# A change to a kernel

A Trainium2 kernel in raw Bass. Each change is traced through the code before it is run; then its result is given, and at the end why.

## The inputs

From the reference program:

~~~python
D_MODEL = 1024
BATCH = 1
SEQ = 1024
DEPTH = 1
D_MIX = D_MODEL
D_CONV = D_MIX // 2
CONV_GROUPS = 8
D_GLA = D_MIX - D_CONV
GLA_HEADS = 4
HEAD_V = D_GLA // GLA_HEADS
HEAD_K = HEAD_V // 2
D_GLA_K = GLA_HEADS * HEAD_K
GATE_RANK = 16
GATE_NORMALIZER = 16.0
CHUNK = 64
D_FF = 2816
CONV_WIDTH = 3
EPS = 1e-6
SPLIT_SIZES = (D_CONV, D_CONV, D_CONV,
               D_GLA_K, D_GLA_K, D_GLA, D_GLA,
               GATE_RANK, GATE_RANK)
D_IN = sum(SPLIT_SIZES)
N_MIXERS = 2
RMS_EPS = 1e-6
MLA_HEADS = 8
QK_NOPE_DIM = 128
QK_ROPE_DIM = 64
V_HEAD_DIM = 128
Q_LORA_RANK = 384
KV_LORA_RANK = 256
ROPE_THETA = 10000.0
Q_BLOCK = 128
MLA_WIDTH = MLA_HEADS * V_HEAD_DIM
MLA_QK_DIM = QK_NOPE_DIM + QK_ROPE_DIM
MLA_IN_WIDTH = Q_LORA_RANK + KV_LORA_RANK + QK_ROPE_DIM + MLA_WIDTH
HYENA_WIDTH = D_MODEL
HYENA_ORDER = 2
SHORT_CONV = 3
POS_EMB_DIM = 33
POS_BANDS = (POS_EMB_DIM - 1) // 2
FILTER_HIDDEN = 64
N_DIRS = 2
DECAY_TARGET = 1e-2
FAST_DECAY_PCT = 0.3
def setup_inputs(seed=0):
    out = dict(first_inputs(seed))
    for name, value in second_inputs(seed + 1).items():
        if name != "x":
            out[name + "_2"] = value
    return out
def setup_inputs(seed=0):
    import zlib
    import numpy as np
    out = dict(_drawn_inputs(seed))
    spreads = {}
    factors = {'gate_bias_fwd': 4.613,
     'gate_bias_bwd': 4.299,
     'l0_norm_2': 8.0,
     'l0_q_norm_2': 8.0,
     'l0_kv_norm_2': 8.0,
     'final_norm_2': 5.9}
    for name, (base, spread) in spreads.items():
        noise = np.random.default_rng([zlib.crc32(name.encode()), seed]).standard_normal(out[name].shape)
        drawn = base * np.exp(spread * noise) if base else spread * noise
        out[name] = jnp.asarray(drawn.astype(out[name].dtype))
    for name, factor in factors.items():
        out[name] = (out[name] * factor).astype(out[name].dtype)
    return out
~~~

## The kernel

This version passes the check below. Parts that the changes do not touch are left out, as marked.

~~~python
from contextlib import ExitStack
import concourse.bass as bass
from concourse import mybir
ACT = mybir.ActivationFunctionType
ALU = mybir.AluOpType
AX = mybir.AxisListType
F32 = mybir.dt.float32
F32R = mybir.dt.float32r
U8 = mybir.dt.uint8
P = 128
T = 1024
HT = 512
D = 1024
KT = D // P
TT = T // P
# ... lines 16 to 20 left out
DMA = 16
EPS = 1e-6
MH = 8
ROPE = 64
# ... lines 25 to 29 left out
STG = 2
U_CONV = 13
U_OUT = 25
U_FF = U_OUT + 16
SP = 5
NS = FT - SP
U_SW = U_FF + 2 * SP
U_DOWN = U_SW + 7 * NS
DK = FT // 2
DOWNS = 7 * DK
U_L0 = U_DOWN + DOWNS
# ... lines 41 to 44 left out
BY_ACT = (1, 2, 3, *range(U_OUT + 2, U_L0 + 4), *range(U_L0 + 5, U_L0 + 14))
# ... lines 46 to 53 left out
SW_TAKEN = [(q + back, part) for q in range(SP, FT + 1) for back, part in ((-1, "C22"), (-1, "C12"), (0, "C11"))
            if SP <= q + back < FT]
SW_TAKEN[0:2] = [(SP, "C22"), (SP, "C11")]
# ... lines 57 to 63 stand in the diff
E_CONV = U_CONV
E_OUT = U_OUT
E_L0 = E_OUT + 2 * KT
# ... lines 67 to 76 left out
def block_kernel(nc, xT, w_units, cols, w_gate, cos_t, sin_t, ident_t, mask_t, outT):
    ctx = ExitStack()
    with ctx:
# ... lines 80 to 83 left out
        def over(*tensors):
            with ExitStack() as s:
                return [s.enter_context(nc.sbuf_tensor(*t)) for t in tensors]
        mix = nc.dram_tensor("mix", (12 * P, T), F32, kind="Internal").ap()
        resid1 = nc.dram_tensor("resid1", (KT, P, T), F32, kind="Internal").ap()
        resid2 = nc.dram_tensor("resid2", (KT, P, T), F32, kind="Internal").ap()
# ... lines 90 to 111 left out
        yo, = over(("yo", [P, KT, T], F32))
# ... lines 113 to 122 left out
        pth, ptl, vh, vl, pp = over(
            ("pth", [P, TT, HT], F32R), ("ptl", [P, TT, HT], F32R), ("vh", [P, TT, 2 * P], F32R),
            ("vl", [P, TT, 2 * P], F32R), ("pp", [P, 4, T], F32))
        y3, res = over(("y3", [P, KT, T], F32), ("res", [P, KT, T], F32))
        sb("region2", [P, 16 * T])
        yah, yal, cum, m01, lr, wg = over(
            ("yah", [P, 4, T], F32R), ("yal", [P, 4, T], F32R), ("cum", [P, HEADS, T], F32),
            ("m01", [P, T], F32), ("lr", [P, T], F32), ("wg", [P, HEADS, P], F32))
        spill, _y, sgo, _z, spv, scf, scb = over(
            ("spill", [P, 3, T], F32), ("pad3", [P, 4, T], F32), ("sgo", [P, T], F32), ("pad4", [P, HEADS, T], F32),
            ("spv", [P, NCH, P], F32), ("scf", [P, HT], F32), ("scb", [P, HT], F32))
        _i, rks, rkw = over(("pad15", [P, 4, T], F32), ("rks", [P, KT, 32], F32), ("rkw", [P, KT, 32], F32))
        _w, xr = over(("pad5", [P, 12, T], F32), ("xr", [P, 2, T], F32))
        uu, t3h, t3l, t4l, t1h, t1l, cc = over(
            ("uu", [P, 2, T], F32), ("t3h", [P, 4, HT], F32R), ("t3l", [P, 4, HT], F32R), ("t4l", [P, 4, HT], F32R),
# ... lines 138 to 143 stand in the diff
        kph, kpl, cost, sint, cl, cq, acc = over(
            ("kph", [P, T], F32R), ("kpl", [P, T], F32R), ("cost", [P, T], F32), ("sint", [P, T], F32),
            ("cl", [P, CT, T], F32R), ("cq", [P, CT, T], F32), ("acc", [P, T], F32))
        _a, _b, knh, knl, rope, qpb = over(
            ("pad6", [P, 4, T], F32), ("pad7", [P, CT, T], F32), ("knh", [P, 2, T], F32R),
# ... lines 149 to 155 left out
        def bank(n):
            return psum[:, n, :]
        def slot(n):
            return psum[:, 2 * n:2 * n + 2, :].rearrange("p a b -> p (a b)")
        def in_slot(n):
            return wh[:, n], wl[:, n]
        EXTRA = ((wx[:, 0], wx[:, 1]), (wx[:, 2], wx[:, 3]))
# ... lines 163 to 167 left out
        SW_PLACES = {"P1": half_slot(2 * SP - 1, 0), "P2": half_slot(2 * SP - 1, 1),
                     "P6": half_slot(2 * SP, 0), "P5": half_slot(2 * SP, 1),
                     "P7": half_slot(2 * SP + 1, 0), "P4": half_slot(2 * SP + 1, 1), "P3": (sw3[:, 0:4], sw3[:, 4:8])}
        T0, T1 = slice(0, HT), slice(HT, T)
# ... lines 172 to 205 left out
        def product_unit(q, kind):
            return U_SW + SW_UNITS.index((q, kind))
        def product_done(q, kind):
            return U_SW + SW_ORDER.index((q, kind)) + 1
        def taken_after(q, part):
            return 2 * SP + SW_TAKEN.index((q, part)) + 1
        def snapped_after(q, n):
            return 3 * (q - SP) + n + 1
        def snap_place(q, n):
            return (root[:, T0], (root[:, T1], rstd[:, T0])[(q - SP) % 2], rstd[:, T1])[n]
        def made(name, piece):
            return 2 * SW_MADE.index(name) + piece + 1
# ... lines 218 to 223 stand in the diff
        def pair_stage(q, s):
            return wstage[:, (U_SW + s) % STG]
        def pair_staged(q, s):
            n = U_SW + 2 * (q - SP) + s
            return w_loaded[n % STG], DMA * (n // STG + 1)
# ... lines 229 to 232 left out
        def ring(u):
            return (u - U_L0 + 1) % RING
        def place(u):
            if u < U_OUT:
                return in_slot(u % RING)
            if u < U_FF + 5:
                return OUT_PLACES[u - U_OUT]
            if u < U_SW:
                return in_slot((u - U_FF + 2) % RING)
            if u < U_DOWN:
                return SW_PLACES[SW_UNITS[u - U_SW][1]]
# ... lines 244 to 250 stand in the diff
                return None
            if U_OUT + 3 <= u < U_OUT + 7:
                return U_OUT
            if u == U_OUT + 7:
                return U_OUT + 1
            if u in (U_OUT + 8, U_OUT + 9):
                return u - 6
            if u in (U_OUT + 10, U_OUT + 11):
                return U_OUT + 1
            if U_OUT + 12 <= u < U_FF + 5:
                return u - DEEP + 1
            if U_FF + 5 <= u < U_FF + 8:
                return u - 3
            if U_SW <= u < U_DOWN:
# ... lines 265 to 268 left out
            if U_DOWN <= u < U_DOWN + 4:
                return product_done(FT - 1, ("P1", "P6", "P5", "P2")[u - U_DOWN])
# ... lines 271 to 277 stand in the diff
        def dram_unit(u):
            return u if u < U_OUT + KT else u - KT if u < U_SW else u - KT - 5 * NS - (DOWNS - FT)
        def down_unit(p):
            return w_units[U_DOWN - KT - 5 * NS + p]
        def left_dram(s):
# ... lines 283 to 288 stand in the diff
            if k < CT:
                return ch[:, PART[k], :], cl[:, PART[k], :]
# ... lines 291 to 293 left out
        def last_out(m, half):
            return bank(7) if m == half == 0 else slot(m % 3)[:, half * HT:half * HT + HT]
# ... lines 296 to 316 left out
        w_loaded = [sem(f"w_loaded{i}") for i in range(STG)]
        w_high, w_split, w_act = sem("w_high"), sem("w_split"), sem("w_act")
        unit_done = sem("unit_done")
        col_in, const_in, tile_in = sem("col_in"), sem("const_in"), [sem(f"tile_in{k}") for k in range(KT)]
        ones_set, m01_set, pad_set = sem("ones_set"), sem("m01_set"), sem("pad_set")
        mask_set = sem("mask_set")
        h_hi, h_lo, sq_ready, sq_used = sem("h_hi"), sem("h_lo"), sem("sq_ready"), sem("sq_used")
        root_ready, rstd_ready, evac = sem("root_ready"), sem("rstd_ready"), sem("evac")
# ... lines 325 to 340 left out
        xr_in = [[sem(f"xr_in{k}{half}") for half in range(2)] for k in range(2)]
        res_scaled, res_ready, res_out = sem("res_scaled"), sem("res_ready"), sem("res_out")
        sw_sum, sw_hi, sw_lo, sw_snap = sem("sw_sum"), sem("sw_hi"), sem("sw_lo"), sem("sw_snap")
        w_sum, val_taken, halves_done = sem("w_sum"), sem("val_taken"), sem("halves_done")
        up_evac, tap_sum, act_silu, a_mul = sem("up_evac"), sem("tap_sum"), sem("act_silu"), sem("a_mul")
# ... lines 346 to 351 stand in the diff
        y_even, y_odd = sem("y_even"), sem("y_odd")
        rope_in, rope_part, kp_sum, kp_hi, kp_lo = sem("rope_in"), sem("rope_part"), sem("kp_sum"), sem("kp_hi"), sem("kp_lo")
# ... lines 354 to 359 left out
        s_inv, p_ready, t_done, pt_hi, pt_lo = sem("s_inv"), sem("p_ready"), sem("t_done"), sem("pt_hi"), sem("pt_lo")
# ... lines 361 to 370 left out
        def wait(eng, s, v):
            if not isinstance(v, int) or v > 0:
                eng.wait_ge(s, v)
        PIECES = (
# ... lines 375 to 381 left out
        AHEAD = ("K0", "K1", "N0", "R0")
        FIRST = ("R0", "N0", "K0", "K1")
        PAIR = len(PIECES[0]) + len(PIECES[1])
        def order_of(pair, par):
            return OPENING if isinstance(pair, int) and pair == par == 0 else PIECES[par]
        def pieces(pair, par, step, place, last):
            base, found = pair * PAIR + (len(AHEAD) + len(PIECES[0]) * par), []
            order = order_of(pair, par)
            for j, (at, where, kind, bk) in enumerate(order):
                if (at, where) == (step, place) and not (last and par and kind in AHEAD):
                    before = max((k + 1 for k in range(j) if order[k][3] == bk), default=bk - 7)
# ... lines 393 to 400 left out
        def _(sync):
            def load(u, s, reuse):
                if reuse is not None:
                    sync.wait_ge(w_split, reuse)
                sync.dma_start(wstage[:, s], w_units[dram_unit(u)]).then_inc(w_loaded[s], DMA)
            load(1, 1, None)
            for b in range(0, KT, 4):
                sync.dma_start(wstage[:, 0, b:b + 4], w_units[dram_unit(2)][:, b:b + 4]).then_inc(w_loaded[0], DMA)
            for k in range(4, KT):
                sync.dma_start(xin[:, k, :], xT[k]).then_inc(tile_in[k], DMA)
            sync.dma_start(rks[:, :, :], w_units[0][:, :, 0:32]).then_inc(rank_in, DMA)
# ... lines 412 to 414 left out
            def load_unit(u):
                load(u, loads(u) % STG, u - STG + 1)
            def load_pair(q):
                sync.wait_ge(w_split, U_SW if q == SP else product_unit(q - 1, "P4") + 1)
                for s in range(2):
                    n = U_SW + 2 * (q - SP) + s
                    sync.dma_start(pair_stage(q, s), w_units[n - KT]).then_inc(w_loaded[n % STG], DMA)
# ... lines 422 to 453 left out
            for h in range(HEADS):
# ... lines 455 to 460 left out
                load_unit(U_CONV + 3 * h + 4)
                load_unit(U_CONV + 3 * h + 5)
                if h + 1 < HEADS:
                    load_q(h + 1)
                load_unit(U_CONV + 3 * h + 6)
# ... lines 466 to 477 stand in the diff
                else:
                    sync.wait_ge(w_split, U_DOWN + s - 4 + 1)
# ... lines 480 to 493 left out
            def load_right(i):
# ... lines 495 to 497 left out
                if n == 0:
                    sync.wait_ge(unit_done, product_done(FT - 1, "P6") if p < 8 else U_DOWN)
                elif n == 1:
                    sync.wait_ge(unit_done, U_DOWN)
# ... lines 502 to 507 left out
                else:
                    sync.wait_ge(unit_done, product_done(FT - 1, "P5") if p < 8 else product_done(FT - 1, "P2"))
# ... lines 510 to 519 stand in the diff
                load_unit(u)
            for q in range(SP, FT):
                load_pair(q)
                if SUMS <= q < SUMS + DK:
                    load_blocks(q - SUMS)
                if SUMS < q <= SUMS + DK:
                    store_sums(q - SUMS - 1)
            load_right(0)
            load_right(1)
            for s in range(DOWNS):
                load_left(s)
                if s + 2 < DK:
# ... lines 532 to 542 stand in the diff
                for k in ((0, 1, 2, 3, 4, 5, 6, 7), (3, 0, 4, 1, 5, 2, 6, 7))[part]:
                    sync.wait_ge(*finished(part, k))
                    sync.dma_start(outT[k, :, PARTS[part]], y3[:, k, PARTS[part]]).then_inc(out_half, DMA)
# ... lines 546 to 550 left out
        def _(pool):
# ... lines 552 to 561 left out
            def split_one(u):
                high, low = place(u)
                if u not in BY_ACT:
# ... lines 565 to 569 left out
                    pool.wait_ge(w_high, u - (u > U_L0 + 4) - sum(v < u for v in BY_ACT))
                else:
                    pool.wait_ge(w_act, BY_ACT.index(u) + 1)
                pool.tensor_tensor(low, stage(u), high.bitcast(F32), ALU.subtract).then_inc(w_split, 1)
            def key_differences(h):
# ... lines 575 to 579 left out
                for rows, last, signal in ((slice(0, CH), CH - 1, to_first), (slice(CH, P), 0, to_last)):
                    pool.tensor_tensor(ko3[rows], c3[rows, :, last:last + 1].to_broadcast([CH, NCH, CH]),
                                       c3[rows], ALU.subtract).then_inc(signal, 1)
# ... lines 583 to 617 left out
            for h in range(HEADS - 1):
                pool.wait_ge(yb_hi, h + 1)
                pool.tensor_tensor(ybl[:, h, :], cum[:, h, :], ybh[:, h, :].bitcast(F32),
                                   ALU.subtract).then_inc(yb_lo, 1)
            for u in range(U_OUT + 3, U_FF + 4):
# ... lines 623 to 630 stand in the diff
            pool.wait_ge(unit_done, U_DOWN)
            pool.tensor_tensor(kw[:, :, :], stage(U_L0 + 4)[:, :, 0:ROPE],
                               col[:, C_L0:C_L0 + KT].unsqueeze(2).to_broadcast([P, KT, ROPE]), ALU.mult).then_inc(w_split, 1)
            pool.wait_ge(h_lo, 5 * KT)
            for u in range(U_L0 + 5, NU):
                split_one(u)
            for part in (1, 2):
                t = PARTS[part]
                pool.wait_ge(rstd_ready, 5 + part)
# ... lines 640 to 643 left out
        def _(pe):
# ... lines 645 to 656 left out
            def first_units():
                for k in range(KT):
                    pe.wait_ge(h_hi, k + 1)
                    for u in (1, 2):
                        if k == 0:
                            pe.wait_ge(w_split, u)
# ... lines 663 to 783 left out
            for c in range(12):
                for k in range(KT):
# ... lines 786 to 788 left out
                    if k == 0:
                        pe.wait_ge(w_split, U_CONV + c + 1)
# ... lines 791 to 797 left out
            def out_half(half, m, ks):
                t = slice(half * HT, half * HT + HT)
                high, low = place(U_OUT + half * KT + m)
                if ks[0] == 0:
                    pe.wait_ge(w_split, U_OUT + half * KT + m + 1)
# ... lines 803 to 828 left out
            def next_layer(n, base, places, emptied, after, sum_bank):
                pe.wait_ge(*emptied(sum_bank))
# ... lines 831 to 837 stand in the diff
                    for k in range(KT):
                        if n == 1 and j == 0:
# ... lines 840 to 851 left out
                for k in range(KT):
                    pe.wait_ge(h_lo, KT + halves_before(n, 1) + k + 1)
# ... lines 854 to 866 left out
            def ff_unit(j, count):
                pe.wait_ge(w_split, count + (U_FF + 1))
                pe.wait_ge(up_evac, count - 3)
                unit(slot(j % 4), (j + 2) % RING, H)
            def fifth_unit(base, rooted, emptied):
                pe.wait_ge(w_split, base + 5)
# ... lines 873 to 880 left out
            for half in range(2):
                for j in (2 * SP - 2, 2 * SP - 1):
                    if not half:
                        pe.wait_ge(w_split, U_FF + j + 1)
# ... lines 885 to 889 left out
                mm.then_inc(halves_done, 1) if not half else None
            def product(q, kind):
                first, second, third = 4 * (q % 2), 4 * (q % 2) + 1, 4 * (q % 2) + 2
                pe.wait_ge(w_split, product_unit(q, kind) + 1)
# ... lines 894 to 904 left out
                high, low = SW_PLACES[kind]
# ... lines 906 to 927 left out
            def down(s):
                f, p = divmod(s, DK)
                high, low = left_place(s)
# ... lines 931 to 992 left out
            for j in range(5, len(L0_SLOTS)):
# ... lines 994 to 998 left out
                pe.wait_ge(w_split, U_L0 + j + 1)
# ... lines 1000 to 1003 left out
                if j in (8, 9):
# ... lines 1005 to 1009 left out
                    sums(slot(3), (c_total, root[:, :])[j - 8]).then_inc(csum_done, 1)
            def scores(pair, par, n):
                c = pair * 16 + (8 * par + n)
                g, q = n // 4, slice(n % 4 * P, n % 4 * P + P)
                wait(pe, s_exp, c - 1)
# ... lines 1015 to 1021 left out
                elif n % 4 == 0:
                    wait(pe, piece_out, pair * PAIR + (len(AHEAD) + len(PIECES[0]) * par + (1 if par else 2) * g))
                    pe.wait_ge(qp_lo, pair * 4 + (2 * g + par + 1))
                for half in range(2):
# ... lines 1026 to 1028 left out
                    for m, (a, b) in enumerate(((qnh, knh[:, par]), (qnh, knl[:, par]), (qnl, knh[:, par]),
                                                ((qps, qpb)[par], kph), ((qps, qpb)[par], kpl))):
                        mm = pe.matmul(slot(n % 2)[:, t], a[:, g, q], b[:, t], start=m == 0, stop=m == 4)
                        if (half, m) == (0, 0) and (n == unit_last(pair, par) or (n == 6 and par == 0)):
                            mm.then_inc(unit_done, 1)
                mm.then_inc(s_done, 1)
            def unit_last(pair, par):
                return 4 if isinstance(pair, int) and pair == par == 0 else 3
# ... lines 1037 to 1048 stand in the diff
                for k in range(TT):
                    for m, (w, x) in enumerate(((vh, pth), (vh, ptl), (vl, pth))):
                        mm = pe.matmul(bank(6), w[:, k, e], x[:, k, :], start=k == 0 and m == 0,
                                       stop=k == TT - 1 and m == 2)
# ... lines 1053 to 1061 left out
            def head_pair(pair, first, last):
                for par in range(2):
                    for n in range(8):
                        scores(pair, par, n)
                        before = (pair, 0) if par else (pair - 1, 1)
# ... lines 1067 to 1078 left out
                        if last and (par, n) in FILL_AT:
                            k = FILL_AT.index((par, n))
                            if k == 0:
                                pe.wait_ge(w_split, U_LAST + 1)
# ... lines 1083 to 1089 left out
            def first_heads(m, ks):
                pe.wait_ge(w_split, U_LAST + m + 1)
# ... lines 1092 to 1110 left out
            for m in range(2, KT - 2):
                pe.wait_ge(w_split, U_LAST + m + 1)
# ... lines 1113 to 1134 left out
            for part in range(3):
                t = PARTS[part]
                for m in (KT - 2, KT - 1):
                    if part == 0:
                        pe.wait_ge(w_split, U_LAST + m + 1)
# ... lines 1140 to 1154 left out
        def _(act):
            act.dma_start(col[:, :], cols).then_inc(col_in, DMA)
            for k in range(4):
                act.dma_start(xin[:, k, :], xT[k]).then_inc(tile_in[k], DMA)
            def high_and_square(src, gain, k, t, used, meanwhile=None):
                act.activation(hh[:, k, t], src, ACT.Copy, scale=col[:, gain + k:gain + k + 1]).then_inc(h_hi, 1)
                if meanwhile is not None:
                    weight_high(meanwhile)
# ... lines 1163 to 1173 stand in the diff
                act.wait_ge(half_sum, count)
                take_root(root[:, half * HT:half * HT + HT], bank(n), D, 0, half_root)
            weight_high(1)
# ... lines 1177 to 1180 left out
            weight_high(3)
            act.wait_ge(norm_sum, 1)
            act.wait_ge(ones_set, 1)
            take_root(root[:, :], slot(0), D, 0, root_ready)
            def gate_logs(g):
# ... lines 1186 to 1189 left out
                else:
                    act.wait_ge(rstd_ready, 1)
# ... lines 1192 to 1230 left out
            def conv_high(j):
                act.wait_ge(conv_sum, j * 3 + 3)
                act.activation(yah[:, j, :], conv[:, :], ACT.Copy).then_inc(ya_hi, 1)
# ... lines 1234 to 1451 left out
            for q in range(SP + 1, FT):
# ... lines 1453 to 1460 left out
                early = q < SP + 3
# ... lines 1462 to 1494 left out
            def phase_done(f, m):
                act.wait_ge(*((down_done, 3 * f + m + 1) if m < 3 else (unit_done, U_DOWN + DK * (f + 1))))
            def taken(f, m):
                to = (m, T1) if f == 0 else (4 + m, T0) if f == 1 else (m, T0) if f == 2 else (4 + m, T1)
                phase_done(f, m)
                act.activation(yo[:, to[0], to[1]], bank(down_bank(f, m)), ACT.Copy).then_inc(y_even, 1)
            def squared(half, m):
# ... lines 1502 to 1510 left out
                act.activation(sq[:, m % 2, t] if m else root[:, t], yo[:, m, t], ACT.Square).then_inc(fsq_ready, 1)
            def residual_moved(k):
                residual_tile(2, 0, k, C_L0)
                act.dma_start(resid2[k, :, T0], yo[:, k, T0]).then_inc(res_out, DMA)
                if k + 2 < KT:
                    act.dma_start(xr[:, k % 2, T0], resid1[k + 2, :, T0]).then_inc(xr_in[k % 2][0], DMA)
            for s in range(7, DOWNS):
# ... lines 1518 to 1522 left out
                if s == 2 * DK:
                    act.wait_ge(res_out, 2 * KT * DMA)
                    for j in range(2):
                        act.wait_ge(act_out[j], FT // 2 * DMA)
                    first_residuals(resid1)
# ... lines 1528 to 1532 left out
                if s == 5 * DK + 5:
                    squared(0, 6)
                    squared(0, 7)
# ... lines 1536 to 1557 stand in the diff
            act.dma_start(sint[:, :], sin_t).then_inc(rope_in, DMA)
            for k in range(KT):
                residual_tile(2, 1, k, C_L0)
            norm_root(2, 1, 0)
            weight_high(U_L0 + 5)
            for n in range(CT):
# ... lines 1564 to 1567 left out
                if n >= 2:
                    weight_high(U_L0 + 4 + n)
# ... lines 1570 to 1576 left out
            act.activation(kph[:, :], yo[:, 1, :], ACT.Copy).then_inc(kp_hi, 1)
# ... lines 1578 to 1580 left out
            for n in range(2):
# ... lines 1582 to 1584 left out
                for k in (range(QT), range(QT, CT))[n]:
                    act.wait_ge(c_norm, k + 1)
                    if k == 0:
                        act.wait_ge(res_out, 4 * KT * DMA)
                    act.activation(ch[:, k, :], c_tile(k), ACT.Copy).then_inc(c_hi, 1)
# ... lines 1590 to 1594 left out
            def piece(number, kind, bk, out_before, pair, par):
                if kind[0] == "R":
                    g = int(kind[1])
                    act.wait_ge(qp_sum, pair * 2 + (3 if kind in AHEAD else 2))
                    for q in (qps, qpb):
                        act.activation(q[:, g, :], rope[:, 0, :], ACT.Copy).then_inc(qp_hi, 1)
# ... lines 1601 to 1609 left out
                act.activation(out, bank(bk), ACT.Copy).then_inc(piece_hi, 1)
# ... lines 1611 to 1643 left out
            def head_pair(pair, first, last):
                for par in range(2):
                    before = (pair, 0) if par else (pair - 1, 1)
# ... lines 1647 to 1724 left out
        def _(dve):
# ... lines 1726 to 1833 left out
            def states(h):
# ... lines 1835 to 1837 left out
                for n in range(NCH - 1):
                    for way, rows, c, to in ((0, slice(0, CH), n, n + 1),
# ... lines 1840 to 1842 left out
                        dve.scalar_tensor_tensor(spv[rows, to, :], spv[rows, c, :],
                                                 dec[rows, h % 2, c:c + 1], chunk_kv(c)[rows, :], ALU.mult,
                                                 ALU.add).then_inc(state_step, 1)
# ... lines 1846 to 1873 left out
            dve.tensor_tensor(ybl[:, HEADS - 1, :], cum[:, HEADS - 1, :], f32(ybh[:, HEADS - 1, :]),
                              ALU.subtract).then_inc(yb_last, 1)
            def add_squares(out, src, m, signal, count):
                if m == 0:
                    dve.tensor_copy(out, src).then_inc(signal, 1)
                else:
                    dve.wait_ge(signal, count)
                    dve.tensor_tensor(out, out, src, ALU.add).then_inc(signal, 1)
            def out_added(half, m):
# ... lines 1883 to 1886 left out
                dve.tensor_tensor(root[:, t], root[:, t], sq[:, m % 2, t], ALU.add).then_inc(acc_step, 1)
            def residual_tile(n, half, k, post, gain):
                t = slice(half * HT, half * HT + HT)
                before = halves_before(n, half)
                low = lambda k: low_of(yo[:, k, t], gain, k, t, KT + before + k + 1)
                if k == 0:
                    dve.wait_ge(half_rstd, 2 * n - 1 + half)
                dve.scalar_tensor_tensor(yo[:, k, t], yo[:, k, t], col[:, post + k:post + k + 1],
                                         rstd[:, t], ALU.mult, ALU.mult).then_inc(res_scaled, 1)
# ... lines 1896 to 1903 stand in the diff
                    dve.tensor_tensor(root[:, t], root[:, t], sq[:, k % 2, t], ALU.add).then_inc(sq_used, 1)
                if k > 1:
                    squares(k - 1)
                if k == KT - 1:
                    low(k)
                    squares(k)
            def norm_inverse(n, half):
                t = slice(half * HT, half * HT + HT)
                dve.wait_ge(root_ready, 2 * n + half)
                dve.reciprocal(rstd[:, t], root[:, t]).then_inc(rstd_ready, 1)
# ... lines 1914 to 1932 left out
            def half_scaled(out, half, signal):
                t = slice(half * HT, half * HT + HT)
                dve.tensor_tensor(out[:, t], bank(half), rstd[:, t], ALU.mult).then_inc(signal, 1)
# ... lines 1936 to 1938 left out
            dve.wait_ge(rstd_ready, 3)
            dve.wait_ge(res_out, 2 * KT * DMA)
            def ff_parts(p):
                return cc[:, 0, :], cc[:, 1 + p % 2, :]
            def projected(p, s):
                dve.wait_ge(unit_done, U_FF + 2 * p + s + 1)
# ... lines 1945 to 1948 left out
            def taps(p, s, nth):
# ... lines 1950 to 1952 left out
                for n in (0, 2):
# ... lines 1954 to 1956 left out
                    dve.scalar_tensor_tensor(part[:, to], uu[:, 1 - s, of], tap(n), part[:, to], ALU.mult,
                                             ALU.add).then_inc(tap_sum, 1)
# ... lines 1959 to 1998 left out
            def block_sums(i):
                low, high = sum_set(i)
# ... lines 2001 to 2007 left out
            def left_low(s):
                high, low = left_place(s)
# ... lines 2010 to 2085 left out
            for q in range(SP + 1, FT):
# ... lines 2087 to 2103 left out
                early = q < SP + 3
# ... lines 2105 to 2127 left out
            def phase_done(f, m):
                dve.wait_ge(*((down_done, 3 * f + m + 1) if m < 3 else (unit_done, U_DOWN + DK * (f + 1))))
            def joined(f, m):
                k, t, before = {3: (m, T0, 8 + m), 4: (4 + m, T0, 4 + m), 5: (m, T1, m)}[f]
                phase_done(f, m)
                dve.wait_ge(y_even, before + 1)
                dve.tensor_tensor(yo[:, k, t], yo[:, k, t], bank(down_bank(f, m)), ALU.add).then_inc(y_odd, 1)
            def added(half, m):
                t = slice(half * HT, half * HT + HT)
                dve.wait_ge(fsq_ready, half * KT + m + 1)
                if m > 1:
                    dve.wait_ge(acc_step, (KT - 1) * (2 + half) + m - 1)
                dve.tensor_tensor(root[:, t], root[:, t], sq[:, m % 2, t], ALU.add).then_inc(acc_step, 1)
# ... lines 2141 to 2146 stand in the diff
                if f == 4 and p in (8, 9, 10):
                    added(0, p - 7)
# ... lines 2149 to 2159 left out
                if s in HALF_AT:
                    residual_tile(2, 0, HALF_AT.index(s), C_FPOST, C_L0)
# ... lines 2162 to 2166 left out
            dve.tensor_copy(yo[:, 5, T1], bank(down_bank(6, 1))).then_inc(y_odd, 1)
            phase_done(6, 3)
            dve.wait_ge(y_even, 13)
# ... lines 2170 to 2179 stand in the diff
            dve.wait_ge(rstd_ready, 5)
            def rotate(src, cosv, sinv, out, tmp, parts, count, signal, mid):
# ... lines 2182 to 2185 left out
                dve.tensor_tensor(out, out, tmp, ALU.add).then_inc(signal, 1)
            dve.wait_ge(unit_done, U_L0 + 1)
            dve.wait_ge(half_tile, 2)
            half_scaled(acc[:, :], 1, evac)
            def key_taken():
                q = ROPE // 2
                dve.wait_ge(res_out, 4 * KT * DMA)
                dve.wait_ge(unit_done, U_L0 + CT)
# ... lines 2194 to 2200 left out
            for n in range(CT):
                if n == CT - 1:
                    key_taken()
                if n:
                    dve.wait_ge(unit_done, U_L0 + (n + 1 if n < CT - 1 else CT + 1))
# ... lines 2206 to 2210 left out
                else:
                    dve.wait_ge(cacc_step, n)
                    dve.tensor_tensor(total, total, sq[:, n % 2, :], ALU.add).then_inc(cacc_step, 1)
            def gate_tile(m):
                dve.wait_ge(unit_done, U_L0 + 7 + m)
# ... lines 2216 to 2226 left out
            dve.tensor_tensor(kpl[:, :], yo[:, 1, :], f32(kph[:, :]), ALU.subtract).then_inc(kp_lo, 1)
            dve.wait_ge(kp_lo, 1)
            for n in range(2):
# ... lines 2230 to 2237 left out
                for k in tiles:
                    dve.wait_ge(c_hi, k + 1)
                    dve.tensor_tensor(cl[:, k, :], c_tile(k), f32(ch[:, k, :]), ALU.subtract).then_inc(c_lo, 1)
# ... lines 2241 to 2244 left out
            def low(dst, src, high_, count, wait, signal):
                dve.wait_ge(wait, count)
                dve.tensor_tensor(dst, src, f32(high_), ALU.subtract).then_inc(signal, 1)
# ... lines 2248 to 2255 left out
            def one_low(q, half, high, highs, lows):
                dve.wait_ge(qp_hi, high)
                for a, b in zip(highs, lows):
                    low = dve.tensor_tensor(q[b:b + 32, half, :], rope[a:a + 32, 0, :], f32(q[a:a + 32, half, :]),
                                            ALU.subtract)
                low.then_inc(qp_lo, 1)
# ... lines 2262 to 2283 left out
            def maxima(pair, par, n):
                c = pair * 16 + (8 * par + n)
                dve.wait_ge(s_done, c + 1)
                dve.reduce_max(stat[:, n % 4, 0:1], slot(n % 2), AX.X).then_inc(s_max, 1)
# ... lines 2288 to 2290 left out
            def inverse_sum(pair, par, n):
                c = pair * 16 + (8 * par + n)
                dve.wait_ge(s_exp, c + 1)
# ... lines 2294 to 2301 stand in the diff
                wait(dve, head_out[g], pair * (2 * DMA) + DMA * par)
                t = slice(g * HT, g * HT + HT)
                dve.tensor_tensor(root[:, t], bank(6), rstd[:, t], ALU.mult).then_inc(og_ready, 1)
            def head_pair(pair, first, last):
                for par in range(2):
                    before = (pair, 0) if par else (pair - 1, 1)
# ... lines 2308 to 2347 left out
            for m in range(KT - 2):
                dve.wait_ge(unit_done, U_LAST + m + 1)
                dve.wait_ge(*residual_in(m))
                if m:
                    dve.tensor_tensor(y3[:, m, :], slot(m % 3), res[:, m, :], ALU.add).then_inc(evac, 1)
                else:
                    dve.tensor_tensor(y3[:, 0, 0:HT], last_out(0, 0), res[:, 0, 0:HT], ALU.add)
                    dve.tensor_tensor(y3[:, 0, HT:T], last_out(0, 1), res[:, 0, HT:T], ALU.add).then_inc(evac, 1)
# ... lines 2356 to 2500 left out
~~~

## The check

Each version is built for the chip and then run in the instruction-level simulator with its race detector on. The run must end, and the outputs must be finite and agree with the reference within bounds. A version can fail by a data race, a semaphore race, a deadlock, NaN or inf, wrong values, a read of memory that it has not written, or a refusal by the build. The simulator fills memory that was never written with NaN and refuses most reads of bytes that still belong to an earlier tile.

## Change 1, to the kernel above

~~~diff
--- before.py
+++ after.py
@@ -57,7 +57,7 @@
 SW_MADE = ("T1", "T3", "B11", "B21", "T2", "T4", "B22")
 SW_RIGHT = {"P1": "B11", "P2": "B21", "P3": "B22", "P4": "T4", "P5": "T1", "P6": "T2", "P7": "T3"}
 LEFT_AT = ((0, 0), (1, 0), (1, 1), (0, 1))
-SUMS = SP + 3
+SUMS = SP + 5
 HALF_AT = tuple(5 * DK + n for n in (9, 10, 12, 13, 15, 16, 18, 19))
 PART = (3, 4, 0, 1, 2)
 L0_SLOTS = (0, 1, 2, 3, 0, 1, 2, 3, 0, 1, 2, 3, 0, 1)
@@ -138,6 +138,7 @@
             ("t1h", [P, 4, HT], F32R), ("t1l", [P, 4, HT], F32R), ("cc", [P, 3, T], F32))
         _g, t3f, t4f, _h, t1f = over(("pad13", [P, 4, T], F32), ("t3f", [P, 4, HT], F32), ("t4f", [P, 4, HT], F32),
                                      ("pad14", [P, 2, T], F32), ("t1f", [P, 4, HT], F32))
+        early, = over(("early", [P, 2, 8, P], F32R))
         _j, late = over(("pad16", [P, 8, T], F32), ("late", [P, 8, HT], F32))
         _x, wx = over(("pad8", [P, 8, T], F32), ("wx", [P, 4, 8, P], F32R))
         kw, = over(("kw", [P, KT, ROPE], F32))
@@ -218,6 +219,8 @@
         def loads(u):
             return u if u < U_SW else u - 5 * NS - DOWNS
         def stage(u):
+            if u == U_L0:
+                return t4f[:, 2:4, :].rearrange("p a (b c) -> p (a b) c", c=P)
             return wstage[:, loads(u) % STG]
         def staged(u):
             return w_loaded[loads(u) % STG], DMA * (loads(u) // STG + 1)
@@ -244,7 +247,7 @@
             if u < U_L0:
                 return left_place(u - U_DOWN)
             if u < U_L0 + 4:
-                return (EXTRA[0], EXTRA[1], in_slot(2), in_slot(1))[u - U_L0]
+                return ((early[:, 0], early[:, 1]), EXTRA[1], in_slot(2), in_slot(1))[u - U_L0]
             return in_slot(ring(u))
         def place_free(u):
             if u <= RING:
@@ -271,7 +274,7 @@
             if U_DOWN <= u < U_L0:
                 return u - 3
             if U_L0 <= u < U_L0 + 4:
-                return (U_DOWN + 6 * DK, U_DOWN + 6 * DK, U_DOWN, U_L0 - 2)[u - U_L0]
+                return (None, U_DOWN + 6 * DK, U_DOWN, U_L0 - 2)[u - U_L0]
             if u in (U_L0 + 5, U_L0 + 6, U_L0 + 7):
                 return U_L0 + (0, 4, 3)[u - U_L0 - 5]
             return u - RING + 1
@@ -283,6 +286,10 @@
             f, p = divmod(s, DK)
             part, upper = ((0, 0), (1, 1), (0, 0), (0, 1), (1, 0), (0, 1), (1, 1))[f]
             return (down_unit if f in (0, 5, 6) else down_sums.__getitem__)(DK * upper + p)[:, 4 * part:4 * part + 4]
+        def residual_place(half, k):
+            return xr[:, k % 2, T1 if half and k // 2 % 2 == 0 else T0]
+        def residual_loaded(n, half, k):
+            return xr_in[k % 2][half], DMA * (4 * (n - 1) + k // 2 + 1)
         def halves_before(n, half):
             return 2 * KT * (n - 1) + KT * half
         def head_parts(k):
@@ -346,6 +353,7 @@
         act_out = [sem(f"act_out{j}") for j in range(2)]
         a_hi, a_lo, down_done = sem("a_hi"), sem("a_lo"), sem("down_done")
         sums_made = sem("sums_made")
+        early_high, early_low = pad_set, halves_done
         left_in, sums_in, sums_out = (q_in, k_in, v_in, const_in), spilled[0], spilled[1]
         def left_loaded(s):
             return left_in[s % 4], DMA * ((2 * HEADS, 2 * HEADS, HEADS, 3)[s % 4] + s // 4 + 1)
@@ -466,12 +474,16 @@
                 if h + 1 < HEADS:
                     load_v(h + 1)
             load_unit(U_OUT + 4)
-            def move_residual(n, half, k, source, dest):
-                t = slice(half * HT, half * HT + HT)
-                sync.wait_ge(res_ready, halves_before(n, half) + k + 1)
-                sync.dma_start(dest[k, :, t], yo[:, k, t]).then_inc(res_out, DMA)
-                if k + 2 < KT:
-                    sync.dma_start(xr[:, k % 2, t], source[k + 2, :, t]).then_inc(xr_in[k % 2][half], DMA)
+            def more_residuals(n, source):
+                sync.wait_ge(res_ready, halves_before(n, 1))
+                for k in (2, 3):
+                    sync.dma_start(residual_place(1, k), source[k, :, T1]).then_inc(xr_in[k % 2][1], DMA)
+            def move_residual(n, k, source, dest):
+                sync.wait_ge(res_ready, halves_before(n, 1) + k + 1)
+                sync.dma_start(dest[k, :, T1], yo[:, k, T1]).then_inc(res_out, DMA)
+                if k + 4 < KT:
+                    sync.wait_ge(*residual_loaded(n, 1, k + 2))
+                    sync.dma_start(residual_place(1, k + 4), source[k + 4, :, T1]).then_inc(xr_in[k % 2][1], DMA)
             def load_left(s):
                 if s < 4:
                     sync.wait_ge(w_split, product_unit(FT - 1, "P4") + 1)
@@ -510,10 +522,12 @@
                 source, half = ((p, 1), (p, 0), (DK + p, 0), (DK + p, 1))[n]
                 sync.dma_start((right_x, right_z, right_w, right_y)[n][p], acts[source, :, half * HT:half * HT + HT])\
                     .then_inc(tile_in[i % DEEP], DMA)
-            for u in range(U_OUT + 5, U_FF + 6):
+            for u in range(U_OUT + 5, U_FF + 5):
                 load_unit(u)
+            more_residuals(1, xT)
+            load_unit(U_FF + 5)
             for k in range(KT):
-                move_residual(1, 1, k, xT, resid1)
+                move_residual(1, k, xT, resid1)
                 if k == 3:
                     load_unit(U_FF + 6)
             for u in range(U_FF + 7, U_SW):
@@ -532,11 +546,18 @@
                     load_right(s + 2)
                 if 5 <= s < 5 + 3 * DK:
                     load_right(DK + s - 5)
-            load(U_L0, loads(U_L0) % STG, U_L0 - 2)
-            for u in range(U_L0 + 1, U_L0 + 7):
+                if s == 4 * DK + 9:
+                    sync.wait_ge(sw_sum, KT + 4 + 4 * DK)
+                    sync.dma_start(stage(U_L0), w_units[dram_unit(U_L0)]).then_inc(w_loaded[loads(U_L0) % STG], DMA)
+            load_unit(U_L0 + 1)
+            load(U_L0 + 2, loads(U_L0 + 2) % STG, U_L0)
+            more_residuals(2, resid1)
+            for u in range(U_L0 + 3, U_L0 + 6):
                 load_unit(u)
             for k in range(KT):
-                move_residual(2, 1, k, resid1, resid2)
+                move_residual(2, k, resid1, resid2)
+                if k == 1:
+                    load_unit(U_L0 + 6)
             for u in range(U_L0 + 7, NU):
                 load_unit(u)
             for part in range(2):
@@ -623,8 +644,8 @@
                 split_one(u)
             pool.wait_ge(half_root, 2)
             split_one(U_FF + 4)
-            pool.wait_ge(w_split, U_L0)
-            for u in range(U_L0, U_L0 + 4):
+            pool.wait_ge(w_split, U_L0 + 2)
+            for u in range(U_L0 + 2, U_L0 + 4):
                 split_one(u)
             pool.wait_ge(half_root, 4)
             pool.wait_ge(*staged(U_L0 + 4))
@@ -831,7 +852,7 @@
                 if n == 2:
                     norm_sum_half(n, 0, sum_bank)
                 for j in range(4):
-                    pe.wait_ge(w_split, base + j + 1)
+                    pe.wait_ge(*((early_low, 2) if n == 2 and j == 0 else (w_split, base + j + 1)))
                     pe.wait_ge(*emptied(2 * j))
                     if n == 2 and j == 3:
                         pe.wait_ge(root_ready, 2 * n)
@@ -1037,12 +1058,14 @@
             def turn(pair, par, n):
                 c = pair * 16 + (8 * par + n)
                 pe.wait_ge(p_ready, c + 1)
-                wait(pe, pt_lo, c)
+                before = pair * 32 + 2 * (8 * par + n)
                 for k in range(TT):
+                    if k in (0, TT // 2):
+                        wait(pe, pt_lo, before - (k == 0))
                     mm = pe.transpose(slot(2)[:, k * P:(k + 1) * P], pp[:, n % 4, k * P:(k + 1) * P], idn[:, :])
                 mm.then_inc(t_done, 1)
             def weigh(pair, par, g, out_before):
-                pe.wait_ge(pt_lo, pair * 16 + (8 * par + 4 * g + 4))
+                pe.wait_ge(pt_lo, pair * 32 + 2 * (8 * par + 4 * g + 4))
                 pe.wait_ge(piece_out, out_before)
                 wait(pe, og_ready, pair * 4 + (2 * par + g))
                 e = slice(par * P, par * P + P)
@@ -1163,11 +1186,11 @@
                 if k >= 3:
                     act.wait_ge(sq_used, used + k - 2)
                 act.activation(sq[:, k % 2, t] if k else root[:, t], src, ACT.Square).then_inc(sq_ready, 1)
-            def weight_high(u):
+            def weight_high(u, signal=None, by=1):
                 act.wait_ge(*staged(u))
                 if place_free(u) is not None:
                     act.wait_ge(unit_done, place_free(u))
-                act.activation(place(u)[0], stage(u), ACT.Copy).then_inc(w_act, 1)
+                act.activation(place(u)[0], stage(u), ACT.Copy).then_inc(signal or w_act, by)
             def take_root(out, src, count, eps, signal):
                 act.activation(out, src, ACT.Sqrt, bias=epsc[:, eps:eps + 1], scale=1.0 / count).then_inc(signal, 1)
             def half_roots(half, n, count):
@@ -1536,22 +1559,23 @@
                     taken(4, 3)
                 if s == 5 * DK + 7:
                     half_roots(0, KT - 1, 3)
+                if s == 5 * DK:
+                    weight_high(U_L0, early_high)
                 for k in range(KT):
                     if s == min(HALF_AT[k] + 1, HALF_AT[-1]):
                         residual_moved(k)
             for m in range(4):
                 squared(1, m)
-            for j in range(2):
-                weight_high(U_L0 + j)
             taken(6, 0)
             squared(1, 4)
             taken(6, 2)
             squared(1, 5)
+            weight_high(U_L0 + 1, w_act, 2)
             squared(1, 6)
             squared(1, 7)
-            weight_high(U_L0 + 2)
             norm_root(2, 0, 6)
             half_roots(1, 7, 4)
+            weight_high(U_L0 + 2)
             weight_high(U_L0 + 3)
             act.wait_ge(unit_done, U_L0)
             act.dma_start(cost[:, :], cos_t).then_inc(rope_in, DMA)
@@ -1896,8 +1920,8 @@
                 if k:
                     low(k - 1)
                 dve.wait_ge(res_scaled, before + k + 1)
-                dve.wait_ge(xr_in[k % 2][half], DMA * (4 * (n - 1) + k // 2 + 1))
-                dve.tensor_tensor(yo[:, k, t], yo[:, k, t], xr[:, k % 2, t], ALU.add).then_inc(res_ready, 1)
+                dve.wait_ge(*residual_loaded(n, half, k))
+                dve.tensor_tensor(yo[:, k, t], yo[:, k, t], residual_place(half, k), ALU.add).then_inc(res_ready, 1)
                 def squares(k):
                     dve.wait_ge(sq_ready, KT + before + k + 1)
                     dve.wait_ge(sq_used, (KT - 1) * (2 * n - 1 + half) + k - 1)
@@ -2141,6 +2165,9 @@
             for s in range(7, DOWNS):
                 a_low(s)
                 f, p = divmod(s, DK)
+                if s == 5 * DK + 1:
+                    dve.wait_ge(early_high, 2)
+                    dve.tensor_tensor(place(U_L0)[1], stage(U_L0), f32(place(U_L0)[0]), ALU.subtract).then_inc(early_low, 1)
                 if f == 4 and p in (4, 5):
                     for m in ((0, 1), (2, 3))[p - 4]:
                         joined(3, m)
@@ -2170,10 +2197,12 @@
             dve.tensor_tensor(yo[:, 7, T1], yo[:, 7, T1], bank(down_bank(6, 3)), ALU.add).then_inc(y_odd, 1)
             for m in range(4, KT):
                 added(1, m)
-            norm_inverse(2, 0)
+            dve.wait_ge(w_act, BY_ACT.index(U_L0 + 1) + 1)
+            dve.tensor_tensor(place(U_L0 + 1)[1], stage(U_L0 + 1), f32(place(U_L0 + 1)[0]), ALU.subtract).then_inc(w_split, 2)
             half_inverse(1, 4)
             for k in range(KT):
                 residual_tile(2, 1, k, C_FPOST, C_L0)
+            norm_inverse(2, 0)
             dve.wait_ge(half_done, 2)
             half_scaled(acc[:, :], 0, half_tile)
             norm_inverse(2, 1)
@@ -2294,8 +2323,10 @@
                 dve.reciprocal(stat[:, n % 4, 3:4], stat[:, n % 4, 2:3]).then_inc(s_inv, 1)
             def turned(pair, par, n):
                 q = slice(n % 4 * P, n % 4 * P + P)
-                low(ptl[:, :, q], slot(2).rearrange("p (k q) -> p k q", k=TT), pth[:, :, q],
-                    pair * 16 + (8 * par + n + 1), pt_hi, pt_lo)
+                for half in range(2):
+                    k = slice(TT // 2 * half, TT // 2 * half + TT // 2)
+                    low(ptl[:, k, q], bank(4 + half).rearrange("p (k q) -> p k q", k=TT // 2), pth[:, k, q],
+                        pair * 16 + (8 * par + n + 1), pt_hi, pt_lo)
             def gated(pair, par, g):
                 dve.wait_ge(pv_done, pair * 4 + (2 * par + g + 1))
                 dve.wait_ge(gate_in[g], pair * (2 * DMA) + DMA * (par + 1))
~~~

### Trace

1. Hunks in order.
- `SUMS` 8 → 10: block loads and stores.
- New overlay `early` [P,2,8,P], F32R.
- `stage(U_L0)` moves to `t4f[:, 2:4]`.
- `place(U_L0)` moves from `EXTRA[0]` to `early`.
- `place_free(U_L0)` becomes None.
- `residual_place` and `residual_loaded`: xr halves and `xr_in`.
- `early_high, early_low = pad_set, halves_done`.
- `more_residuals` and `move_residual`: sync queue, `res_ready`, `xr_in`.
- Sync load order around U_FF+5 and U_L0..U_L0+6.
- Pool splits only U_L0+2 and U_L0+3.
- PE waits `early_low` for j=0 of n=2.
- `turn`/`weigh`/`turned`: `pt_lo` counts double.
- `weight_high` gains a signal and a step; ACT order changes.
- DVE makes the lows of U_L0 and U_L0+1; `norm_inverse(2, 0)` moves.

2. `SUMS`. FT=22, DK=11, q runs 5..21. Loads happen for q=10..20 (i=0..10) and stores for q=11..21 (i=0..10). All eleven are stored inside the loop, so this closes.

3. Counters of the new split. ACT gives `early_high` one increment for U_L0 and raises `w_act` by 2 at U_L0+1, so `BY_ACT.index(U_L0 + 1) + 1` is reached. DVE raises `w_split` by 2, from U_L0 to U_L0+2, and Pool waits for exactly that. `halves_done` has one PE increment in the printed lines, so 2 is reached with DVE's. `pad_set` needs one earlier increment, in an unprinted line. No stall appears here.

4. Staging. Sync loads U_L0 at s=53 into 7T..8T; ACT reads it at s=55 and DVE at s=56. U_L0+2 is loaded once `w_split` is at least U_L0. DVE reaches that only after the low at s=56, which follows ACT's wait on `staged(U_L0)`, so the two increments of one `w_loaded` are ordered. U_L0+3 waits for U_L0+2 and U_L0+4 for U_L0+3. These orders hold.

5. Probability transposes. Chunk c makes two `pt_lo` increments. `turn` waits 2c-1 for the first bank and 2c for the second; `turned` reads `bank(4)`, then `bank(5)`, which are the halves of `slot(2)`. `weigh` waits 2(c+1) at the group's last chunk. For n=0 the waits are at most 0 and are skipped. The counts match.

6. Residual tiles. Half 1 uses T1 for k=0,1,4,5 and T0 for 2,3,6,7. `more_residuals` waits `res_ready` 8 (n=1) or 24 (n=2), so DVE has finished all half-0 reads of T0. `resid1` was stored before DVE passed `res_out` 2*KT*DMA, which precedes `res_ready` 24. Data order holds. Is the load of k=2 ordered after the load of k=0, both on `xr_in[0][1]`? `res_ready` 8 directly proves the half-0 loads. The Trainium skill (DMA: Bandwidth & Descriptors) warns that two DMAs in flight on one semaphore can meet a wait with mixed increments. `first_residuals` is unprinted, so this stays a possible fault.

7. Layout of `early`. `over` closes its stack, so every `over` after region2 in the printed run starts at the same base. Then `uu` is 0..2T, `t3h` 2T..4T, `t4f` 6T..8T and `wx` 8T..12T. `early` has 2*8*128 = 2048 elements, so it is 0..2T. `kw`, `over(("kw", [P, KT, ROPE], F32))`, has 512 elements: 0..512. So `kw` lies on `early[:, 0, 0:4, :]`, the high part of U_L0 for k=0..3. Before the change U_L0 lived in `wx[:, 0]` at 8T, clear of `kw`.

8. Is `uu` finished when `early` is written? ACT writes at s=55, deep in the down phase, after the product loops and phase waits on `unit_done`. That use is past.

9. Who writes `kw`, and when? Pool runs `pool.wait_ge(half_root, 4)`, `pool.wait_ge(*staged(U_L0 + 4))`, `pool.wait_ge(unit_done, U_DOWN)`, then `pool.tensor_tensor(kw[:, :, :], ...)`. `unit_done` U_DOWN only says the products ended.

10. What does `half_root` 4 prove? ACT's `half_roots(1, 7, 4)` takes the root of the down output's second half. It stands before `for k in range(KT): residual_tile(2, 1, k, C_L0)`. DVE likewise runs `half_inverse(1, 4)` and only then `residual_tile(2, 1, k, ...)`. So `half_root` 4 precedes every half-1 `hh` tile of layer 2.

11. What does `staged(U_L0 + 4)` prove? Its load waits `w_split` U_L0+3, which is Pool's low of U_L0+2. Pool's two splits need ACT highs with `place_free` U_DOWN and U_L0-2. The preceding `more_residuals(2, resid1)` needs `res_ready` 24, all of half 0. None of this requires `unit_done` U_L0+1 or any half-1 `h_lo`. Pool's `pool.wait_ge(h_lo, 5 * KT)` comes after the `kw` write.

12. When does PE read `early`? `next_layer` does half 0 for j=0..3, then `for k in range(KT): pe.wait_ge(h_lo, KT + halves_before(n, 1) + k + 1)`. With n=2 that is 33..40, the half-1 tiles. U_L0's weights serve this half too; the inner matmul lines are unprinted, but the layer's units cover both halves, and `place(U_L0)` is where its weights were made. At k=0 PE needs `early[:, 0, 0]` after `h_lo` 33, which follows `half_root` 4, DVE's reciprocal and the residual tiles. Pool may write `kw` from `half_root` 4 on. Nothing orders that write behind these reads; PE's later wait for the fifth weight is in the other direction.

13. Could data dependence save it? `kw` reads only the stage of U_L0+4 and `col`, neither derived from unit U_L0. The write is therefore free to land before PE's second half, and if so wrong weights would also be multiplied. The hazard survives.

14. Other new operands: DVE and ACT access `early` and `t4f` in SBUF, which is legal, and partition starts are 0. Later users `kph` (0..T), `cost` (2T..) and `cl` (4T..9T) come after their own waits; `cost` does not touch `early`.

15. Weighing. The `kw` write against PE's half-1 reads of `early[:, 0, 0:4]` has no ordering wait on any schedule. The shared `xr_in` semaphore is a second, possible fault resting on an unprinted helper. The forecast is a reported data race.

Verdict before the run: it fails with a data race (chance of passing: 9 in 100).

### Result

The version failed with a data race.

~~~text
RaceCondition: Single-core race (core 0)
READ(early) without proper synchronization with prior op WRITE(kw) which is Pool instruction #102, but this READ is only synchronized with Pool instructions through #101.
Prior Instruction I-1018 :  PL TensorTensor wait:S[unit_done]>=170 out=[dt.float32@kw_set:[[512, 128], [1, 512]]] in=[dt.float32@wstage_set+1024:[[2048, 128], [128, 8], [1, 64]], dt.float32@col_set+32:[[202, 128], [1, 8], [0, 64]]] op=AluOpType.mult  update:S[w_split]++1
Current Instruction I-6625 :  PE Matmult wait:S[h_lo]>=33 out=[dt.float32@psum_set+512:[[4096, 128], [1, 512]]] in=[dt.float32r@hh_set+512:[[8192, 128], [1, 512]], dt.float32r@early_set:[[2048, 128], [1, 128]]] start_tensor_calc=True stop_tensor_calc=False tile_size=(128, 128) tile_position=(0, 0) 
~~~

## Trying a fix

Steps 7 and 12 found this: Pool's I-1018 writes `kw` after `unit_done` 170, which is `U_DOWN`; PE's I-6625 reads `early` at `h_lo` 33. Pool must wait for `U_L0 + 1`; sync's `load_unit(U_L0 + 6)`, needing `w_split` from `kw`, must then follow residual loads 6 and 7.

~~~diff
--- before.py
+++ after.py
@@ -557,5 +557,5 @@
             for k in range(KT):
                 move_residual(2, k, resid1, resid2)
-                if k == 1:
+                if k == 3:
                     load_unit(U_L0 + 6)
             for u in range(U_L0 + 7, NU):
@@ -650,5 +650,5 @@
             pool.wait_ge(half_root, 4)
             pool.wait_ge(*staged(U_L0 + 4))
-            pool.wait_ge(unit_done, U_DOWN)
+            pool.wait_ge(unit_done, U_L0 + 1)
             pool.tensor_tensor(kw[:, :, :], stage(U_L0 + 4)[:, :, 0:ROPE],
                                col[:, C_L0:C_L0 + KT].unsqueeze(2).to_broadcast([P, KT, ROPE]), ALU.mult).then_inc(w_split, 1)
~~~

`unit_done` at `U_L0 + 1` follows PE's last use of `early` in both halves, so `kw` can no longer meet those reads. The new risk is a cycle: `load_unit(U_L0 + 6)` now waits for half 1, whose tiles 6 and 7 are loaded at k=2 and k=3. Placing it after k=3 breaks that cycle. The unprinted place of the fifth unit, likely after half 1, and the shared `xr_in` remain as risks. Chance of passing: 79 in 100.

The patched version failed with a data race.

~~~text
RaceCondition: Single-core race (core 0)
READ(rstd) without proper synchronization with prior op WRITE(rstd) which is DVE instruction #1053, but this READ is only synchronized with DVE instructions through #1050.
Prior Instruction I-14758 : DVE Reciprocal wait:S[root_ready]>=4 out=[dt.float32@rstd_set:[[1024, 128], [1, 512]]] in=[dt.float32@root_set:[[1024, 128], [1, 512]]]  update:S[rstd_ready]++1
Current Instruction I-14760 : DVE TensorTensor wait:S[half_done]>=2 out=[dt.float32@acc_set:[[1024, 128], [1, 512]]] in=[dt.float32@psum_set:[[4096, 128], [1, 512]], dt.float32@rstd_set:[[1024, 128], [1, 512]]] op=AluOpType.mult  update:S[half_tile]++1
~~~

### A second try, on top of the first

The race on `early` is gone: the run passed PE's `h_lo` 33 read without that report, and a second fault now shows. Prior I-14758, DVE instruction #1053, is `norm_inverse(2, 0)`: it waits `root_ready` 4 and writes `rstd` T0. Current I-14760 is `half_scaled(acc[:, :], 0, half_tile)`: it waits only `half_done` 2, a PE count, and reads that T0, synchronized with DVE through #1050. The Trainium skill (VectorE: DVE Perf Modes) says the pipeline drain does not make a same-engine read after write safe. The change moved `norm_inverse(2, 0)` behind the `residual_tile(2, 1, ...)` loop, whose later DVE waits used to cover the write. A repair has to wait for the reciprocal: `rstd_ready` 4, one before the 5 awaited after `norm_inverse(2, 1)`. That keeps the new order.

~~~diff
--- before.py
+++ after.py
@@ -2205,4 +2205,5 @@
             norm_inverse(2, 0)
             dve.wait_ge(half_done, 2)
+            dve.wait_ge(rstd_ready, 4)
             half_scaled(acc[:, :], 0, half_tile)
             norm_inverse(2, 1)
~~~

The wait makes the scaling follow the reciprocal that fills `rstd` T0, and the count is reached because the signalling instruction stands just before it on the same engine. `half_scaled(acc[:, :], 1, evac)` already follows the wait for 5. The run stopped before `unit_done` `U_L0 + 1`, so the fifth unit, the moved load and the split transposes are still untried; a stall or another race there is the main risk. Chance of passing: 77 in 100.

The patched version passed the check.

The pass confirms that the first patch's two hunks and the added wait suffice together; it was not run on a chip, and no hunk is proven alone. The waits cure both faults, giving up the `kw` write's overlap with PE's second half and a `U_L0 + 6` load issued before tiles 6 and 7. "Pool must wait" is too strong: moving `kw` clear of `early` was another option. The fifth unit's place was guessed. That the first try's run had passed PE's `h_lo` 33 read and stopped before `unit_done` `U_L0 + 1` is inferred: its message shows only that `half_done` 2 was reached.

## Why change 1 failed

The rule, from code and messages, is that a write to a reused place must be ordered after the place's last reader, and a read of a result after its writer, which on VectorE program order alone does not give. Before the change, the weights in `EXTRA[0]` did not share bytes with `kw`, and the tile loop stood between reciprocal and scaling.

A chip could be harmed by the overlap: these are shared SBUF bytes, and the Trainium skill's overview says that engines are ordered only by semaphores. A write landing first gives wrong weights.

The trace in hindsight. The forecast was right. Step 12, on the layout of step 7, decided it. One sentence of step 5 is false as written: `n` restarts at 0 for every head, so the waits in `turn` are at most 0 only for chunk 0. At `par` = 1, `n` = 0 in pair 0 they are 15 and 16. The counts of that step still match, and the verdict does not rest on it.

Step 1 listed the moved `norm_inverse(2, 0)`, but no later step tested it. The run of the first try showed that it was a second fault, behind the one on `early`.

Step 6's `xr_in` doubt rested on the left-out `first_residuals`. The patched version has the same loads, so the check accepts them; the chip stays open. Steps 3 and 14 leaned on left-out lines.

To carry over. When an operand is moved into an overlaid region, list every tensor at those bytes and check that each later writer is ordered after the operand's last reader, here PE's second half. When a wait is added, check that no load it needs stands behind it, or behind another wait that it now holds up, on any queue. When a producer is moved next to its consumer on VectorE, check for a semaphore wait between them.
